# Two-layer modulated block with MLA, sliding-window and differential attention

A Trainium2 kernel in Tile, and a series of changes to it. Each change is traced through the code, then its result is given.

The kernel runs two layers over 512 tokens of width 1024, keeping activations transposed and splitting fp32 operands into high and low parts that `mm3` multiplies in three matmuls. Most weights arrive by DMA in `wr` tiles, ACT with DVE or GpSimd splits them, PE accumulates in PSUM, and the three attention branches are merged under tanh gates before `out_phase`. The next layer's modulation is computed by the generator `mod_late`, whose steps are interleaved with other work through `some` and `bg_step`. Each tag of a pool is a fixed number of slots, such as two for `wr` and eight each for `u` and `big`, given out in the order of first writes and freed after a tile's last reader. The framework derives the semaphores from the tile accesses, and `behind` adds issue-order edges on single engines.

## The inputs

The reference program's inputs, by name, type and shape:

~~~text
x: float32 [1, 512, 1024]
c: float32 [1, 1024]
w_ada: float32 [2, 1024, 3072]
b_ada: float32 [2, 3072]
g_pre: float32 [2, 1024]
g_post: float32 [2, 1024]
w_in: float32 [2, 1024, 7328]
g_q: float32 [2, 256]
w_uq: float32 [2, 256, 768]
g_kv: float32 [2, 128]
w_ukv: float32 [2, 128, 1024]
sink: float32 [2, 8]
lam_q1: float32 [2, 64]
lam_k1: float32 [2, 64]
lam_q2: float32 [2, 64]
lam_k2: float32 [2, 64]
g_sub: float32 [2, 128]
w_o_mla: float32 [2, 512, 1024]
w_o_swa: float32 [2, 512, 1024]
w_o_diff: float32 [2, 512, 1024]
w_out: float32 [2, 1024, 1024]
rel_bias: float32 [32, 12]
~~~

## The kernel

This version passes the check below. Parts that the changes do not touch are left out, as marked.

~~~python
import math
from contextlib import ExitStack, contextmanager, nullcontext
import numpy as np
import concourse.bass as bass
import concourse.tile as tile
from concourse import mybir
from concourse._compat import with_exitstack
from concourse.masks import make_identity
F32 = mybir.dt.float32
F32R = mybir.dt.float32r
AF = mybir.ActivationFunctionType
ALU = mybir.AluOpType
AX = mybir.AxisListType
P = 128
S = 512
D = 1024
KT = D // P
NT = S // P
DEPTH = 2
EPS = 1e-6
NEG = -1e30
C_MLA = 0
N_MLA = 416
C_ZA = 416
C_QB = 928
C_KB = 1440
C_VB = 1568
C_ZB = 1696
C_QC = 2208
C_KC = 2720
C_VC = 3232
C_ZC = 3744
C_G = 4256
PR_SHIFT = 0
PR_SCALE = 8
PR_GPRE = 16
PR_GQ = 48
PR_GKV = 52
PR_GSUB = 54
PR_ROWS = 56
PR_STEP = {PR_SHIFT: 32, PR_SCALE: 32, PR_GPRE: 8, PR_GQ: 2, PR_GKV: 1, PR_GSUB: 1}
@with_exitstack
def hybrid_kernel(ctx, tc, x, c, w_ada, b_ada, g_pre, g_post, w_in, g_q, w_uq, g_kv, w_ukv,
# ... lines 44 to 46 left out
    sb = ctx.enter_context(tc.tile_pool(name="sb", bufs=1))
    ps = ctx.enter_context(tc.tile_pool(name="ps", bufs=1, space=bass.MemoryType.PSUM))
    dr = ctx.enter_context(tc.tile_pool(name="dr", bufs=1, space=bass.MemoryType.DRAM))
    pe, act, dve, pool, sp = nc.tensor, nc.scalar, nc.vector, nc.gpsimd, nc.sync
    count = [0]
    BUFS = dict(wr=2, wh=3, wl=3, big=8, op=12, u=8, zz=4, o=4, p=2, pt=6, tf=2, ta=2, x5=2)
    def T(tag, shape, dt=F32, bufs=None):
        count[0] += 1
        return sb.tile(shape, dt, tag=tag, name=f"{tag}_{count[0]}",
                       bufs=bufs or BUFS.get(tag, 1))
    def stat(n):
        return T("st", [P, n], F32, 24)
    PB = dict(dn=2, pj=1, av=1, sc=2, tr=2)
    def Q(tag):
        count[0] += 1
        return ps.tile([P, S], F32, tag=tag, name=f"ps_{tag}_{count[0]}", bufs=PB[tag])
    def f(ap):
        return ap.bitcast(F32)
    def act_copy(out_, in_, scale=1.0):
        return act.activation(out=out_, in_=in_, func=AF.Copy, scale=scale)
    def sub(out_, a, b, eng=None):
        return (eng or dve).tensor_tensor(out=out_, in0=a, in1=b, op=ALU.subtract)
    def mm3(o, ah, al, bh, bl, start, stop):
        pe.matmul(o, ah, bh, start=start, stop=False)
        pe.matmul(o, ah, bl, start=False, stop=False)
        pe.matmul(o, al, bh, start=False, stop=stop)
    fence = []
    @contextmanager
    def behind(*ins):
        with ExitStack() as es:
            for i in ins or fence:
                es.enter_context(tc.issue_after(i.ins))
            yield
    units = []
    def wunit(parts, big=False):
        raw = T("wr", [P, 1024])
        h = T("big" if big else "wh", [P, 1024], F32R)
# ... lines 84 to 95 left out
    WOFF = [100]
# ... lines 97 to 112 left out
    x1d = dr.tile([S, D], F32, tag="x1d", name="x1d")
# ... lines 114 to 116 left out
    def mod_load(l, j, n, tags):
        tags = iter(tags)
        res = []
        for which in range(2):
            raws = [T(next(tags), [P, KT // n, n * P]) for _ in range(n)]
            for i, raw in enumerate(raws):
                loads.append(sp.dma_start(out=raw, in_=w_ada[l].rearrange("(p k) b -> p k b", k=KT)
                             [:, i * (KT // n):(i + 1) * (KT // n),
                              which * D + j * P:which * D + (j + n) * P]))
            res.append([raws[k * n // KT][:, k % (KT // n)] for k in range(KT)])
        return res
    xt0 = [T("big", [P, D]) for _ in range(NT)]
    sp.dma_start(out=cT, in_=c.rearrange("b (p k) -> p (b k)", k=KT))
    src0 = mod_load(0, 0, 1, ("wh", "wl"))
    prm = [T("tf", [P, P]) for _ in range(2)]
    sp.dma_start(out=prm[0][0:16, :], in_=b_ada[0, 0:2 * D].rearrange("(a b) -> a b", b=P))
    sp.dma_start(out=prm[0][16:32, :], in_=g_pre.rearrange("l (a b) -> (l a) b", b=P))
    for k, src, n in ((PR_GQ, g_q, 2), (PR_GKV, g_kv, 1), (PR_GSUB, g_sub, 1)):
        pool.dma_start(out=prm[1][k - 32:k - 32 + n * DEPTH, :],
                       in_=src.rearrange("l (a b) -> (l a) b", b=P))
# ... lines 137 to 140 left out
    for i, n in enumerate((32, PR_ROWS - 32)):
# ... lines 142 to 144 left out
        dve.tensor_copy(out=prT[i], in_=prps[:, 0:n])
    def par(l, k, i=0, n=1):
        lo = k + l * PR_STEP[k] + i
        return prT[lo // 32][:, lo % 32:lo % 32 + n]
    th = stat(KT)
    act.activation(out=th, in_=cT, func=AF.Tanh, scale=0.5)
    dve.scalar_tensor_tensor(out=cact, in0=th, scalar=1.0, in1=cT, op0=ALU.add, op1=ALU.mult)
    dve.tensor_scalar(out=cact, in0=cact, scalar1=0.5, scalar2=None, op0=ALU.mult)
    stts, amuls, sums = [], [], []
    def mod_chunk(l, j, n, srcs, on_pe):
        pst = Q("tr")
# ... lines 156 to 165 left out
        for k in range(KT):
            for which, src, acc in accs:
                with behind(*(stts if k < 4 else amuls)[-1:]) if stts else nullcontext():
                    if k == 0:
                        end = dve.tensor_scalar(out=acc, in0=src[0], scalar1=cact[:, 0:1],
                                                scalar2=None, op0=ALU.mult)
                    else:
                        end = dve.scalar_tensor_tensor(out=acc, in0=src[k],
                                                       scalar=cact[:, k:k + 1], in1=acc,
# ... lines 175 to 181 left out
        dve.tensor_tensor(out=ashf[l][:, js], in0=pst[:, 0:n],
                          in1=par(l, PR_SHIFT, j, n), op=ALU.add)
        dve.scalar_tensor_tensor(out=amul[l][:, js], in0=pst[:, n:2 * n], scalar=1.0,
                                 in1=par(l, PR_SCALE, j, n),
                                 op0=ALU.add, op1=ALU.add)
        end = dve.tensor_tensor(out=amul[l][:, js], in0=amul[l][:, js],
                          in1=par(l, PR_GPRE, j, n), op=ALU.mult)
        sums.append(mm)
        amuls.append(end)
    def mod_rows(l, which):
        acc = T("big", [P, D])
        for k in range(KT):
            raw = T("wr", [P, 1024])
            sp.dma_start(out=raw, in_=w_ada[l].rearrange("(p k) b -> p k b", k=KT)
                         [:, k, which * D:(which + 1) * D])
            if k == 0:
                dve.tensor_scalar(out=acc, in0=raw, scalar1=cact[:, 0:1], scalar2=None,
                                  op0=ALU.mult)
            else:
                dve.scalar_tensor_tensor(out=acc, in0=raw, scalar=cact[:, k:k + 1], in1=acc,
                                         op0=ALU.mult, op1=ALU.add)
            yield acc
    def mod_late(l):
        for q in range(4):
            which, j = q // 2, 4 * (q % 2)
            acc = T("u" if q < 2 else "big", [P, S])
            for k in range(0, KT, 2):
                raw = T("wr", [P, 2, S])
                sp.dma_start(out=raw, in_=w_ada[l].rearrange("(p k) b -> p k b", k=KT)
                             [:, k:k + 2, q * S:(q + 1) * S])
                if k == 0:
                    dve.tensor_scalar(out=acc, in0=raw[:, 0], scalar1=cact[:, 0:1],
                                      scalar2=None, op0=ALU.mult)
                for i in range(k == 0, 2):
                    dve.scalar_tensor_tensor(out=acc, in0=raw[:, i],
                                             scalar=cact[:, k + i:k + i + 1], in1=acc,
                                             op0=ALU.mult, op1=ALU.add)
                yield
            pst = Q("dn")
            for i in range(4):
                pe.matmul(pst[:, i:i + 1], acc[:, i * P:(i + 1) * P], ones[:, 0:1],
                          start=True, stop=True)
            js = slice(j, j + 4)
            if which == 0:
                dve.tensor_tensor(out=ashf[l][:, js], in0=pst[:, 0:4],
                                  in1=par(l, PR_SHIFT, j, 4), op=ALU.add)
            else:
                dve.scalar_tensor_tensor(out=amul[l][:, js], in0=pst[:, 0:4], scalar=1.0,
                                         in1=par(l, PR_SCALE, j, 4),
                                         op0=ALU.add, op1=ALU.add)
                dve.tensor_tensor(out=amul[l][:, js], in0=amul[l][:, js],
                                  in1=par(l, PR_GPRE, j, 4), op=ALU.mult)
    bg = []
    gate_acc = [None]
    def background(l, late):
        yield from late
        for a in mod_rows(l, 2):
            yield
        gate_acc[0] = a
    def bg_step(n=1):
        for _ in range(n):
            if bg and next(bg[0], bg) is bg:
                bg.clear()
    def gate_rows(l):
# ... lines 246 to 248 left out
        for hf in range(2):
            lo = hf * S
            g = T("x5", [P, 896])
            sp.dma_start(out=g[:, :S], in_=b_ada[l:l + 1, 2 * D + lo:2 * D + lo + S]
                         .broadcast_to([P, S]))
            gp = T("tf", [P, S])
            sp.dma_start(out=gp, in_=g_post[l:l + 1, lo:lo + S].broadcast_to([P, S]))
            pg = Q("sc")
            ah = T("pt", [P, S], F32R)
            al = T("pt", [P, S], F32R)
            act_copy(ah, acc[:, lo:lo + S])
            sub(al, acc[:, lo:lo + S], f(ah))
            pe.matmul(pg, onesr, ah, start=True, stop=False)
            pe.matmul(pg, onesr, al, start=False, stop=True)
# ... lines 263 to 266 left out
    def rms_cols(ssq, n, cols):
        ms = stat(cols)
        rs = stat(cols)
        for i in range(cols):
            dve.tensor_scalar(out=ms[:, i:i + 1], in0=ssq[:, i:i + 1], scalar1=1.0 / n[i],
                              scalar2=EPS, op0=ALU.mult, op1=ALU.add)
        pool.tensor_tensor(out=rs, in0=ms, in1=mhalf[:, 0:cols], op=ALU.pow)
        return rs
    def rms_of(ms, eps):
        me, rs = stat(1), stat(1)
        dve.tensor_scalar(out=me, in0=ms, scalar1=eps, scalar2=None, op0=ALU.add)
        pool.tensor_tensor(out=rs, in0=me, in1=mhalf[:, 0:1], op=ALU.pow)
        return rs
    def normed(xt):
        xn = T("big", [P, D])
        ms = stat(1)
        act.activation(out=xn, in_=xt, func=AF.Square, scale=D ** -0.5, accum_out=ms)
        rs = rms_of(ms, EPS)
        dve.tensor_scalar(out=xn, in0=xt, scalar1=rs[:, 0:1], scalar2=None, op0=ALU.mult)
        return xn
    def new_hT():
        return T("hTh", [P, KT, S], F32R), T("hTl", [P, KT, S], F32R)
    ZK = 3
    AT = {0: (0,), 1: (1,), 2: (2,), 4: (3,)}
    CH = [(1, 1, ("wh", "wl"), (1,)),
          (2, 2, ("wh", "wl", "big", "big"), ()), (4, 2, ("big",) * 4, ()),
          (6, 2, ("big",) * 4, ())]
    def layer0_input():
        hh, hl = new_hT()
# ... lines 296 to 302 left out
        for j in range(1, KT):
            act_copy(xT[j], trs[j])
        acc = acc4(True)
        zp = [Q("dn"), Q("dn"), Q("tr")]
        ws = mla_in_weights(0)
        for j in range(KT):
# ... lines 309 to 312 left out
            sp.dma_start(out=zr, in_=w_in[0][j * P:(j + 1) * P, C_ZA:C_ZA + ZK * P])
            act_copy(zh[:, 0:ZK * P], zr)
            sub(zl[:, 0:ZK * P], zr, f(zh[:, 0:ZK * P]), pool)
            for i in AT.get(j, ()):
                mod_chunk(0, *CH[i][0:2], mod_load(0, *CH[i][0:3]), CH[i][3])
            act.activation(out=xT[j], in_=xT[j] if j else trs[0], func=AF.Identity,
                           scale=amul[0][:, j:j + 1], bias=ashf[0][:, j:j + 1])
            act_copy(hh[:, j], xT[j])
            sub(hl[:, j], xT[j], f(hh[:, j]))
            mla_in_step(acc, w, j, hh, hl)
            with behind(sums[-1]) if j == 1 else nullcontext():
                for i in range(ZK):
                    cs_ = slice(i * P, (i + 1) * P)
                    mm3(zp[i], zh[:, cs_], zl[:, cs_], hh[:, j], hl[:, j], j == 0, j == KT - 1)
        return hh, hl, acc, [silu_of(T("zz", [P, S]), z) for z in zp]
    def boundary_tok(l, t, xt, hh, hl):
        xn = normed(xt)
        for hf in range(2):
# ... lines 331 to 335 left out
            for k in range(4):
                j = hf * 4 + k
                if hf == 0:
                    dve.tensor_scalar(out=hx[:, k], in0=tr[:, k * P:(k + 1) * P],
                                      scalar1=amul[l][:, j:j + 1], scalar2=ashf[l][:, j:j + 1],
                                      op0=ALU.mult, op1=ALU.add)
                else:
                    act.activation(out=hx[:, k], in_=tr[:, k * P:(k + 1) * P], func=AF.Identity,
                                   scale=amul[l][:, j:j + 1], bias=ashf[l][:, j:j + 1])
            dh = hh[:, hf * 4:hf * 4 + 4, t * P:(t + 1) * P]
            dl = hl[:, hf * 4:hf * 4 + 4, t * P:(t + 1) * P]
            ia = act_copy(dh, hx)
            iv = sub(dl, hx, f(dh))
        return ia, iv
# ... lines 350 to 355 left out
    def setup_small():
        sp.dma_start(out=rk, in_=rope_k.rearrange("(t p) c -> p t c", p=P))
        sp.dma_start(out=rq, in_=rope_q)
        sp.dma_start(out=sinkt[:, 0:DEPTH * 8], in_=sink.rearrange("(o l) h -> o (l h)", o=1).broadcast_to([P, DEPTH * 8]))
        for l in range(DEPTH):
            li = 0.8 - 0.6 * math.exp(-0.3 * l)
            lt = T("tf", [P, 4, 64])
            for i, src in enumerate((lam_q1, lam_k1, lam_q2, lam_k2)):
                sp.dma_start(out=lt[:, i], in_=src[l:l + 1, :].broadcast_to([P, 64]))
            e = stat(2)
            for i in range(2):
                dve.tensor_tensor(out=lt[:, 2 * i], in0=lt[:, 2 * i], in1=lt[:, 2 * i + 1],
                                  op=ALU.mult)
                dve.tensor_reduce(out=e[:, i:i + 1], in_=lt[:, 2 * i], axis=AX.X, op=ALU.add)
            act.activation(out=e, in_=e, func=AF.Exp)
            nl = lamc[:, 2 * l:2 * l + 1]
            dve.tensor_scalar(out=nl, in0=e[:, 1:2], scalar1=e[:, 0:1], scalar2=-li,
                              op0=ALU.subtract, op1=ALU.add)
            lam_neg.append(nl)
            gs = lamc[:, 2 * l + 1:2 * l + 2]
            dve.tensor_scalar(out=gs, in0=par(l, PR_GSUB), scalar1=0.5 * (1.0 - li), scalar2=None,
                              op0=ALU.mult)
            gsub.append(gs)
    def setup_bias():
        oh = T("wr", [P, 1024])
        sp.dma_start(out=oh[0:33, 0:1023], in_=onehot)
        rb = T("rb", [P, 12])
        sp.dma_start(out=rb[0:32, :], in_=rel_bias)
        dve.memset(rb[32:33, 0:8], 1.0)
        dve.memset(rb[32:33, 8:12], 0.0)
        bt = T("wr", [P, 1024])
        for lo, hi in ((0, 512), (512, 1023)):
            pb = Q("dn")
            pe.matmul(pb[0:12, 0:hi - lo], rb[0:33, :], oh[0:33, lo:hi], start=True, stop=True)
            dve.tensor_copy(out=bt[0:12, lo:hi], in_=pb[0:12, 0:hi - lo])
        bd = dr.tile([12, 1024], F32, tag="bd", name="bd")
        sp.dma_start(out=bd[:, 0:1023], in_=bt[0:12, 0:1023])
        for h in range(8):
            at = yield
            d2 = dr.tile([P, 512], F32, tag=f"bs{h}", name=f"bs{h}")
            with behind(at):
                sp.dma_start(out=d2[:, 0:511], in_=bd[h:h + 1, 256:767].broadcast_to([P, 511]))
            bias_s.append(d2)
        for h in range(4):
            at = yield
            d2 = dr.tile([P, 1024], F32, tag=f"bq{h}", name=f"bq{h}")
            with behind(at):
                sp.dma_start(out=d2[:, 0:1023], in_=bd[8 + h:9 + h, 0:1023].broadcast_to([P, 1023]))
            bias_d.append(d2)
    def skewed(d2, pitch, n):
        a = d2[0:1, :]
        return bass.AP(tensor=a.tensor, offset=a.offset + 127, ap=[[pitch, P], [1, n]])
    def softmax_tail(p_, s_, n):
        rr = stat(n)
        dve.reciprocal(out=rr, in_=s_)
        return rr
    def proj_T(l, col, hh, hl):
        wh, wl = wunit([(0, 1024, w_in[l][:, col:col + P].rearrange("(k p) c -> p k c", p=P), KT)])
        acc = Q("dn")
        for k in range(KT):
            mm3(acc, wh[:, k * P:(k + 1) * P], wl[:, k * P:(k + 1) * P], hh[:, k], hl[:, k],
                k == 0, k == KT - 1)
        return acc
    def silu_z(l, col, hh, hl):
        zz = T("zz", [P, S])
        z = proj_T(l, col, hh, hl)
        return silu_of(zz, z)
    def silu_of(zz, z):
        act.activation(out=zz, in_=z, func=AF.Tanh, scale=0.5)
        dve.scalar_tensor_tensor(out=zz, in0=zz, scalar=1.0, in1=z, op0=ALU.add, op1=ALU.mult)
        return zz
    def split_u(o):
        uh = T("u", [P, S], F32R)
        ul = T("u", [P, S], F32R)
        act_copy(uh, o)
        sub(ul, o, f(uh))
        return uh, ul
    def gate_tanh(l, b, j, hh, hl):
        g = proj_T(l, C_G + b * D + j * P, hh, hl)
        t = T("tf", [P, S])
        act.activation(out=t, in_=g, func=AF.Tanh, scale=0.5)
        return t
    early = {}
    NB_EARLY = 6
    NC_LATE = 3
    FN = 1
    MPOS = (5, 6, 7, 8, 9, 10, 11, 12)
    ZBS = 1
    def gates_early(l, hh, hl, some):
        for j in range(NB_EARLY):
            d = dr.tile([P, S], F32, tag=f"gb{l}_{j}", name=f"gb{l}_{j}", bufs=1)
            early[l, 1, j] = d
            t = gate_tanh(l, 1, j, hh, hl)
            act.dma_start(out=d, in_=t)
            some(j)
        for j in range(NC_LATE, KT):
            d = dr.tile([P, S], F32, tag=f"gc{l}_{j}", name=f"gc{l}_{j}", bufs=1)
            early[l, 2, j] = d
            t = gate_tanh(l, 2, j, hh, hl)
            act.dma_start(out=d, in_=t)
            some(8 + j)
    def gates_late(l, hh, hl):
        t4 = T("p", [P, 4, S])
        for j in range(4):
            if (l, 2, j) in early:
                sp.dma_start(out=t4[:, j], in_=early[l, 2, j])
            else:
                g = proj_T(l, C_G + 2 * D + j * P, hh, hl)
                act.activation(out=t4[:, j], in_=g, func=AF.Tanh, scale=0.5)
        return t4
    def merge_steps(l, b, w_o, u, hh, hl, m, res, t4=None):
        last = b == 2
        for j in range(KT):
# ... lines 469 to 476 left out
            elif (l, b, j) in early:
                t = T("tf", [P, S])
                sp.dma_start(out=t, in_=early[l, b, j])
            else:
                t = gate_tanh(l, b, j, hh, hl)
            if j % 2 == 0:
                wh, wl = wunit([(0, 1024, w_o[l][:, j * P:(j + 2) * P]
                                 .rearrange("(k p) c -> p k c", p=P), 4)])
            if b == 0 and j % 2 == 0:
                m.append(T("big", [P, 2, S]))
            if last:
                mh = T("op", [P, S], F32R)
                ml = T("op" if j < 4 else "pt", [P, S], F32R)
            o = Q("dn")
            for k in range(4):
                lo = k * 256 + (j % 2) * P
                mm3(o, wh[:, lo:lo + P], wl[:, lo:lo + P], u[k][0], u[k][1], k == 0, k == 3)
            if b == 0:
                dve.scalar_tensor_tensor(out=m[j // 2][:, j % 2], in0=t, scalar=1.0, in1=o,
                                         op0=ALU.add, op1=ALU.mult)
            else:
                mj = m[j // 2][:, j % 2]
                dve.scalar_tensor_tensor(out=t, in0=t, scalar=1.0, in1=o,
                                         op0=ALU.add, op1=ALU.mult)
                if last:
                    pool.tensor_tensor(out=t, in0=t, in1=mj, op=ALU.add)
                    act_copy(mh, t, 0.5)
                    dve.scalar_tensor_tensor(out=ml, in0=t, scalar=0.5, in1=f(mh),
                                             op0=ALU.mult, op1=ALU.subtract)
                    res.append((mh, ml))
                else:
                    dve.tensor_tensor(out=mj, in0=mj, in1=t, op=ALU.add)
            yield
    def merge(*args, t4=None):
        res = []
        for _ in merge_steps(*args, res, t4):
            pass
        return res
    def mla_in_weights(l):
        wts = []
        for k in range(0, KT, 2):
            raw = T("wr", [P, 1024])
            rv = raw[:, :2 * N_MLA].rearrange("p (k c) -> p k c", k=2)
            sp.dma_start(out=rv, in_=w_in[l][k * P:(k + 2) * P, C_MLA:C_MLA + N_MLA]
                         .rearrange("(k p) c -> p k c", p=P))
            if k % 4 == 0:
                lt = T("p", [P, 4, S], F32R)
            for i in range(2):
                h = T("u", [P, S], F32R)
                lw = lt[:, k % 4 + i]
                act_copy(h[:, :N_MLA], rv[:, i])
                sub(lw[:, :N_MLA], rv[:, i], f(h[:, :N_MLA]), pool if l == 0 else dve)
                wts.append((h, lw))
            yield wts[k]
            yield wts[k + 1]
    def acc4(first):
        return [Q("sc" if first else "dn") for _ in range(2)] + [Q("pj"), Q("av")]
    def mla_in_step(acc, w, k, hh, hl):
        for t in range(NT):
            mm3(acc[t][:, :N_MLA], hh[:, k, t * P:(t + 1) * P], hl[:, k, t * P:(t + 1) * P],
                w[0][:, :N_MLA], w[1][:, :N_MLA], k == 0, k == KT - 1)
    def mla_inputs(l, acc, rest):
        cl = [T("big", [P, 2, S], F32R) for _ in range(3)]
        kp = T("kp", [P, S], F32R)
        for t in range(NT):
            a = acc[t]
            cn = T('ta' if t < 2 else 'pt', [P, S])
            ssq = stat(2)
            act.activation(out=cn[:, 0:256], in_=a[:, 0:256], func=AF.Square,
                           accum_out=ssq[:, 0:1])
            act.activation(out=cn[:, 256:384], in_=a[:, 256:384], func=AF.Square,
                           accum_out=ssq[:, 1:2])
            rs = rms_cols(ssq, [256, 128], 2)
            act_copy(cn[:, 0:256], a[:, 0:256], rs[:, 0:1])
            act_copy(cn[:, 256:384], a[:, 256:384], rs[:, 1:2])
            ro = T("ro", [P, 96], F32, 2)
            dve.tensor_tensor(out=ro[:, 0:32], in0=a[:, 384:416], in1=rk[:, t, 0:32], op=ALU.mult)
            dve.tensor_tensor(out=ro[:, 32:48], in0=a[:, 400:416], in1=rk[:, t, 32:48],
                              op=ALU.mult)
            dve.tensor_tensor(out=ro[:, 48:64], in0=a[:, 384:400], in1=rk[:, t, 48:64],
                              op=ALU.mult)
            for i in range(2):
                dve.tensor_tensor(out=cn[:, 384 + 32 * i:416 + 32 * i], in0=ro[:, 0:32],
                                  in1=ro[:, 32:64], op=ALU.add)
            tr = Q("tr")
            for i in range(3):
                pe.transpose(tr[:, i * P:(i + 1) * P], cn[:, i * P:(i + 1) * P], ident)
            ins = pe.transpose(tr[0:64, 384:512], cn[:, 384:448], ident)
            if rest:
                rest(t, ins)
            ts_ = slice(t * P, (t + 1) * P)
            for i in range(3):
                act_copy(cl[i][:, 0, ts_], tr[:, i * P:(i + 1) * P])
                sub(cl[i][:, 1, ts_], tr[:, i * P:(i + 1) * P], f(cl[i][:, 0, ts_]))
            act_copy(kp[0:64, ts_], tr[0:64, 384:512])
            sub(kp[64:128, ts_], tr[0:64, 384:512], f(kp[0:64, ts_]))
        return cl, kp
    def mla_v(l, cl):
        raw = T("wr", [P, 1024])
        h = T("wh", [P, 1024], F32R)
        sp.dma_start(out=raw, in_=w_ukv[l])
        rv = raw.rearrange("p (h b) -> p h b", h=8)[:, :, 64:128]
        hv = h[:, 0:512].rearrange("p (h b) -> p h b", h=8)
        lv = h[:, 512:1024].rearrange("p (h b) -> p h b", h=8)
        with behind():
            act_copy(hv, rv, par(l, PR_GKV))
            dve.scalar_tensor_tensor(out=lv, in0=rv, scalar=par(l, PR_GKV), in1=f(hv),
                                     op0=ALU.mult, op1=ALU.subtract)
        v = []
        for t in range(NT):
            a = Q("sc")
            ts_ = slice(t * P, (t + 1) * P)
            mm3(a, cl[2][:, 0, ts_], cl[2][:, 1, ts_], h[:, 0:512], h[:, 512:1024], True, True)
            vt = T("big", [P, 8, P], F32R)
            av = a.rearrange("p (h b) -> p h b", h=8)
            act_copy(vt[:, :, 0:64], av)
            sub(vt[:, :, 64:128], av, f(vt[:, :, 0:64]))
            v.append(vt)
        return v
    def mla_pair_weights(l, p, tag="pt"):
        raw = T(tag, [P, S])
        qraw = raw[:, 0:384].rearrange("p (k c) -> p k c", k=2)
        kraw = T(tag, [P, S])[:, 0:256]
        with behind(loads[-2]) if l == 0 else nullcontext():
            sp.dma_start(out=qraw, in_=w_uq[l][:, p * 192:(p + 1) * 192]
                         .rearrange("(k p) c -> p k c", p=P))
            sp.dma_start(out=kraw, in_=w_ukv[l][:, p * 256:(p + 1) * 256])
        h = T("x5", [P, 2, 640], F32R)
        with behind():
            for k in range(2):
                src = raw[:, k * 192:(k + 1) * 192].rearrange("p (h c) -> p h c", h=2)
                hv = h[:, 0, k * 256:(k + 1) * 256].rearrange("p (h c) -> p h c", h=2)
                lv = h[:, 1, k * 256:(k + 1) * 256].rearrange("p (h c) -> p h c", h=2)
                g = par(l, PR_GQ, k)
                for dst, s0, n in ((0, 0, 96), (96, 80, 16), (112, 64, 16)):
                    act_copy(hv[:, :, dst:dst + n], src[:, :, s0:s0 + n], g)
                    dve.scalar_tensor_tensor(out=lv[:, :, dst:dst + n], in0=src[:, :, s0:s0 + n],
                                             scalar=g, in1=f(hv[:, :, dst:dst + n]),
                                             op0=ALU.mult, op1=ALU.subtract)
            src = kraw.rearrange("p (h c) -> p h c", h=2)[:, :, 0:64]
            hv = h[:, 0, 512:640].rearrange("p (h c) -> p h c", h=2)
            lv = h[:, 1, 512:640].rearrange("p (h c) -> p h c", h=2)
            g = par(l, PR_GKV)
            act_copy(hv, src, g)
            dve.scalar_tensor_tensor(out=lv, in0=src, scalar=g, in1=f(hv),
                                     op0=ALU.mult, op1=ALU.subtract)
        return h
    def pipelined(first, second, n):
        prev = first(0)
        for i in range(n):
            nxt = first(i + 1) if i + 1 < n else None
            second(i, prev)
            prev = nxt
    def transposed_block(blocks):
        tr = Q("tr")
        for i, b in enumerate(blocks):
            pe.transpose(tr[:, i * P:(i + 1) * P], b, ident)
        ph = T("pt", [P, S], F32R)
        pl = T("pt", [P, S], F32R)
        act_copy(ph, tr)
        sub(pl, tr, f(ph))
        return ph, pl
    def av_step(av, v, ph, pl, first, last):
        if not last:
            pe.matmul(av, v, ph, start=first, stop=False)
            pe.matmul(av[0:64], v[:, 0:64], pl, start=False, stop=False)
        else:
            pe.matmul(av[0:64], v[:, 0:64], pl, start=False, stop=False)
            pe.matmul(av, v, ph, start=False, stop=True)
    def mla_attention(l, cl, kp, v, wts):
        o_all = []
        ks, qs = {}, {}
        def weights(p):
            if p < 4 and p not in wts:
                wts[p] = mla_pair_weights(l, p)
        def prep(h):
# ... lines 653 to 656 left out
            if i == 0:
# ... lines 658 to 660 left out
                for j in range(2):
                    kh, kl = ts[2 * j:2 * j + 2]
                    src = ka[j * 64:(j + 1) * 64]
                    act_copy(kh[0:64], src)
                    sub(kl[0:64], src, f(kh[0:64]))
                    dve.tensor_copy(out=kh[64:128], in_=f(kp[0:64]))
# ... lines 667 to 701 left out
        def second(h, pr):
            i = h % 2
            op = o_all[h // 2]
            av = Q("av")
            for kb in range(NT):
                ph, pl = transposed_block([pr[:, t, kb * P:(kb + 1) * P] for t in range(NT)])
                av_step(av, v[kb][:, h], ph, pl, kb == 0, kb == NT - 1)
            ol = T("ta", [P, S])
            act_copy(ol[0:64], av[64:128])
            dve.tensor_tensor(out=op[i * 64:(i + 1) * 64], in0=av[0:64], in1=ol[0:64], op=ALU.add)
# ... lines 712 to 715 left out
    def gate_u(o, zz):
        dve.scalar_tensor_tensor(out=o, in0=o, scalar=0.5, in1=zz, op0=ALU.mult, op1=ALU.mult)
        return split_u(o)
    def stack_q(l, col, hh, hl):
        qq = [T("op", [P, S], F32R) for _ in range(2)]
        src = proj_T(l, col, hh, hl)
        for i in range(2):
            q = qq[i]
            hi = slice(i * 64, i * 64 + 64)
            lo = slice(64 - i * 64, 128 - i * 64)
            act_copy(q[hi], src[hi], 0.125)
            dve.scalar_tensor_tensor(out=q[lo], in0=src[hi], scalar=0.125, in1=f(q[hi]),
                                     op0=ALU.mult, op1=ALU.subtract)
        return qq
    def stack_k(src, i, kh):
        hi = slice(i * 64, i * 64 + 64)
        lo = slice(64 - i * 64, 128 - i * 64)
        act_copy(kh[hi], src[hi])
        dve.tensor_copy(out=kh[lo], in_=f(kh[hi]))
        return kh
    def v_transposed(vp):
        vf = T("tf", [P, S])
        act_copy(vf, vp)
        tr = Q("pj")
        for t in range(NT):
            pe.transpose(tr[:, t * P:(t + 1) * P], vf[:, t * P:(t + 1) * P], ident)
        return tr
    def swa_kv(l, hh, hl):
        ts = [T("op", [P, S], F32R) for _ in range(4)]
        ka = proj_T(l, C_KB, hh, hl)
        kk = []
        for g in range(2):
            kh = stack_k(ka, g, ts[2 * g])
            kl = ts[2 * g + 1]
            hi = slice(g * 64, g * 64 + 64)
            lo = slice(64 - g * 64, 128 - g * 64)
            sub(kl[hi], ka[hi], f(kh[hi]))
            dve.tensor_copy(out=kl[lo], in_=f(kl[hi]))
            kk.append((kh, kl))
        vt = T("big", [P, 8, P], F32R)
        tr = v_transposed(proj_T(l, C_VB, hh, hl))
        src = tr.rearrange("p (t b) -> p t b", b=64)
        act_copy(vt[:, :, 0:64], src)
        sub(vt[:, :, 64:128], src, f(vt[:, :, 0:64]))
        return kk, vt
    def swa_q(l, hh, hl, some):
        qs = []
        for i in range(4):
            some(16 + i)
            qs += stack_q(l, C_QB + i * P, hh, hl)
        return qs
# ... lines 767 to 846 left out
    def diff_attention(l, hh, hl, fill):
# ... lines 848 to 901 left out
        for hd in range(2):
            ops[hd] = diff_qkv(l, hd, hh, hl)
        with tc.high_priority(offset=20):
            pr = first(0)
        for hd in range(4):
            zc[hd] = silu_z(l, C_ZC + hd * P, hh, hl)
            fill(FN)
            if hd + 1 < 4:
                with tc.high_priority(offset=20):
                    nxt = first(hd + 1)
            with tc.high_priority(offset=20):
                second(hd, pr)
            pr = nxt
# ... lines 915 to 917 left out
    def out_half(l, hf, mm):
        us = [wunit([(0, 1024, w_out[l][k * 256:(k + 1) * 256, hf * S:(hf + 1) * S]
                      .rearrange("(k p) c -> p k c", p=P), 2)], hf == 1 and k < 2) for k in range(4)]
        return us
    def out_phase(l, mm, gg, nhh, nhl):
# ... lines 923 to 942 left out
        us = out_half(l, 1, mm)
        ws = list(mla_in_weights(l + 1)) if nhh is not None else None
        for t in range(NT):
            ts_ = slice(t * P, (t + 1) * P)
            y, ms = ys[t]
            xt = T("big", [P, D])
            sp.dma_start(out=xt, in_=xin[l][t * P:(t + 1) * P, :])
            a = Q("dn")
# ... lines 951 to 966 left out
            if nhh is not None:
                ends = boundary_tok(l + 1, t, xt, nhh, nhl)
                if t == NT - 1:
                    fence[:] = ends
        return ws
    ZR = (1, 3, 5, 6, 8)
    def rest_of_layer(l, hh, hl, acc, za):
        rest = None
        if l == 0:
            fence[:] = [amuls[-1]]
            wh, wl = wunit([(0, 1024, w_in[l][:, C_ZA + 3 * P:C_ZA + 4 * P]
                             .rearrange("(k p) c -> p k c", p=P), KT)])
            z3 = Q("dn")
            def part(lo, hi):
                for k in range(lo, hi):
                    mm3(z3, wh[:, k * P:(k + 1) * P], wl[:, k * P:(k + 1) * P], hh[:, k],
                        hl[:, k], k == 0, k == KT - 1)
            def rest(t, ins):
                with behind(ins):
                    part(*ZR[t:t + 2])
                if t == NT - 1:
                    za.append(silu_of(T("zz", [P, S]), z3))
            part(0, ZR[0])
        else:
            za = za + [silu_z(l, C_ZA + i * P, hh, hl) for i in range(4)]
        if l == 0:
            fence[:] = [amuls[2]]
        wts = {0: mla_pair_weights(l, 0, "ta")}
        cl, kp = mla_inputs(l, acc, rest)
        v = mla_v(l, cl)
        if l == 0:
            fence.clear()
        oa = mla_attention(l, cl, kp, v, wts)
        tables = [setup_bias()] if l == 0 else []
        for t in tables:
            next(t)
        WOFF[0] = 4000
        fence.clear()
        late = mod_late(l + 1) if l + 1 < DEPTH else iter(())
        spread = [8]
        def table():
            if tables:
                try:
                    tables[0].send(units[-1])
                except StopIteration:
                    tables.clear()
        def some(at):
            table()
            if at in MPOS and spread[0] > 0:
                spread[0] -= 1
                next(late, None)
        gates_early(l, hh, hl, some)
        WOFF[0] = 2000
        kk, vb = swa_kv(l, hh, hl)
        qs = swa_q(l, hh, hl, some)
        while spread[0] > 0:
            some(MPOS[0])
        for _ in range(12):
            table()
        ua = [gate_u(oa[i], za[i]) for i in range(4)]
        m = []
        ob = swa_attention(l, qs, kk, vb)
        bg[:] = [background(l, late)]
        zb = []
        for i in range(4):
            zb.append(silu_z(l, C_ZB + i * P, hh, hl))
            bg_step(ZBS)
        ub = [gate_u(ob[i], zb[i]) for i in range(4)]
        merge(l, 0, w_o_mla, ua, hh, hl, m)
        mb = merge_steps(l, 1, w_o_swa, ub, hh, hl, m, None)
        od = diff_attention(l, hh, hl, lambda n: [next(mb) for _ in range(n)])
        for _ in mb:
            pass
        t4 = gates_late(l, hh, hl)
        gg = gate_rows(l)
        return merge(l, 2, w_o_diff, od, hh, hl, m, t4=t4), gg
    hh, hl, acc, za = layer0_input()
    with behind(loads[-1]):
        setup_small()
    for l in range(DEPTH):
        if l > 0:
# ... lines 1048 to 1051 left out
        mm, gg = rest_of_layer(l, hh, hl, acc, za)
        hh, hl = new_hT() if l + 1 < DEPTH else (None, None)
        ws = out_phase(l, mm, gg, hh, hl)
_INS = ['x', 'c', 'w_ada', 'b_ada', 'g_pre', 'g_post', 'w_in', 'g_q', 'w_uq', 'g_kv', 'w_ukv',
        'sink', 'lam_q1', 'lam_k1', 'lam_q2', 'lam_k2', 'g_sub', 'w_o_mla', 'w_o_swa', 'w_o_diff',
        'w_out', 'rel_bias']
def _bucket(rel):
    n = abs(rel)
    if n < 8:
        b = n
    else:
        b = 8 + sum(n >= e for e in (12, 16, 23, 32, 46, 64, 91))
    return b + (16 if rel > 0 else 0)
def _constants():
    inv = np.float32(10000.0) ** (-np.arange(0, 32, 2, dtype=np.float32) / np.float32(32))
# ... lines 1067 to 1075 left out
    rq = (rq * scale).astype(np.float32)
    oh = np.zeros((33, 1023), np.float32)
    for i in range(1023):
        rel = i - 511
        oh[_bucket(rel), i] = 1.0
        if abs(rel) > 128:
            oh[32, i] = NEG
    return rq, rk, oh
def kernel(**inputs):
    import concourse.bacc as _bacc
# ... lines 1086 to 1088 left out
    def add(name, a):
        a = np.ascontiguousarray(a)
        arrays[f"in_{name}"] = a
        args.append(nc.dram_tensor(f"in_{name}", a.shape, mybir.dt.from_np(a.dtype),
                                   kind="ExternalInput").ap())
    for name in _INS:
        a = np.asarray(inputs[name])
        add(name, a[0] if name == 'x' else a)
    for name, a in zip(('rope_q', 'rope_k', 'onehot'), _constants()):
        add(name, a)
    o = nc.dram_tensor("out_x", (S, D), F32, kind="ExternalOutput").ap()
    args.append(o)
    with tile.TileContext(nc, schedule_with_timeline_sim=True) as tc:
        hybrid_kernel(tc, *args)
    res = _run(nc, [arrays], core_ids=[0])
    return res.results[0]["out_x"].reshape(1, S, D)
~~~

## The check

Each version is built for the chip and then run in the instruction-level simulator with its race detector on. The run must end, and the outputs must be finite and agree with the reference within bounds. A version can fail by a data race (a PSUM bank conflict among them), a semaphore race, a deadlock, NaN or inf, wrong values, a read of memory that it has not written, or a refusal by the build. The simulator fills memory that was never written with NaN and refuses most reads of bytes that still belong to an earlier tile. Tile gives a tile its slot at its first write; tiles of one tag take their slots in the order in which the code first writes them, while other ready work may be reordered; a deadlock over slots is found when the kernel is built.

## Change 1, to the kernel above

~~~diff
--- before.py
+++ after.py
@@ -204,7 +204,7 @@
     def mod_late(l):
         for q in range(4):
             which, j = q // 2, 4 * (q % 2)
-            acc = T("u" if q < 2 else "big", [P, S])
+            acc = T("big", [P, S])
             for k in range(0, KT, 2):
                 raw = T("wr", [P, 2, S])
                 sp.dma_start(out=raw, in_=w_ada[l].rearrange("(p k) b -> p k b", k=KT)
@@ -377,13 +377,13 @@
                               op0=ALU.mult)
             gsub.append(gs)
     def setup_bias():
-        oh = T("wr", [P, 1024])
+        room = T("p", [P, NT, S]).rearrange("p (a b) c -> p a (b c)", a=2)
+        oh, bt = room[:, 0], room[:, 1]
         sp.dma_start(out=oh[0:33, 0:1023], in_=onehot)
         rb = T("rb", [P, 12])
         sp.dma_start(out=rb[0:32, :], in_=rel_bias)
         dve.memset(rb[32:33, 0:8], 1.0)
         dve.memset(rb[32:33, 8:12], 0.0)
-        bt = T("wr", [P, 1024])
         for lo, hi in ((0, 512), (512, 1023)):
             pb = Q("dn")
             pe.matmul(pb[0:12, 0:hi - lo], rb[0:33, :], oh[0:33, lo:hi], start=True, stop=True)
@@ -439,7 +439,7 @@
     NB_EARLY = 6
     NC_LATE = 3
     FN = 1
-    MPOS = (5, 6, 7, 8, 9, 10, 11, 12)
+    MPOS = ()
     ZBS = 1
     def gates_early(l, hh, hl, some):
         for j in range(NB_EARLY):
@@ -1019,8 +1019,6 @@
         WOFF[0] = 2000
         kk, vb = swa_kv(l, hh, hl)
         qs = swa_q(l, hh, hl, some)
-        while spread[0] > 0:
-            some(MPOS[0])
         for _ in range(12):
             table()
         ua = [gate_u(oa[i], za[i]) for i in range(4)]
~~~

The change moves every `acc` of `mod_late` to tag `big`, puts `oh` and `bt` in one `p` tile, empties `MPOS`, and drops the loop that finished the spread steps. Two things are to be checked: whether each `acc` gets a `big` slot without waiting on work that needs the `wr` slots of its `raw` tiles, and whether `room` gets and frees a `p` slot between its neighbours' uses.

With `MPOS = ()`, `some` calls only `table()`, so the `bg_step` after `zb[0]` writes the first `acc`. Ahead of it in `big`, which has eight slots, stand three `cl` and four `vt` tiles read by `mla_attention`, and the `vt` of `swa_kv` read by `swa_attention`. Both calls come before the first `raw`, so their releases need no `wr` tile behind it. Each `raw` is read by `dve` operations into an `acc` that has its slot, so both `wr` slots turn over. `merge` adds four `m` tiles. The `pst` matmuls read one `acc` before the next is written, so one `acc` and the `m` tiles make five of eight, and the kernel above already holds one such `acc` in `big` there. `yield from late` comes before `mod_rows`, and `gate_rows(l)` before `out_phase`, so the writes of `ashf` and `amul` still come ahead of `boundary_tok` in the code.

`room` holds 2048 values per partition, and its view gives `oh` and `bt` 1024 columns each for 1023 used. The two `lt` tiles of `mla_in_weights` have their readers in `mla_in_step`, earlier in the code. The onehot load, two matmuls, two copies and the store to `bd` all precede the first `at = yield`. The twelve table loads read `bd`, so the store's completion frees the `p` slot without later work.

Verdict: it passes the check.

Result: the version passed the check.

## Change 2, to the kernel above

~~~diff
--- before.py
+++ after.py
@@ -204,7 +204,7 @@
     def mod_late(l):
         for q in range(4):
             which, j = q // 2, 4 * (q % 2)
-            acc = T("u" if q < 2 else "big", [P, S])
+            acc = T("big", [P, S])
             for k in range(0, KT, 2):
                 raw = T("wr", [P, 2, S])
                 sp.dma_start(out=raw, in_=w_ada[l].rearrange("(p k) b -> p k b", k=KT)
@@ -1019,8 +1019,6 @@
         WOFF[0] = 2000
         kk, vb = swa_kv(l, hh, hl)
         qs = swa_q(l, hh, hl, some)
-        while spread[0] > 0:
-            some(MPOS[0])
         for _ in range(12):
             table()
         ua = [gate_u(oa[i], za[i]) for i in range(4)]
~~~

The change gives every `acc` of `mod_late` the tag `big` and removes the loop that ran the remaining spread steps before `ua` is formed. Two things are to be checked: whether each `acc`, now possibly live across `swa_attention` and the merges, leaves `big` enough slots for them to proceed, and whether the steps left to `background` all write `ashf` and `amul` before `boundary_tok` reads them.

`some` receives 0 to 5, 11 to 15 and 16 to 19, and `MPOS` matches 5, 11 and 12. Three of the four steps of the first `acc` therefore precede `swa_attention`, and it stays live until the `pst` matmuls after `zb[1]`. When it is first written, three `cl` and four `vt` tiles stand ahead in `big`, so it fits as the eighth. `mla_attention`, traced earlier, frees those seven, and the `vt` of `swa_kv` takes one. Each `acc` is read by its `pst` matmuls before the next is written, so the four `m` tiles of `merge` and one `acc` make five of eight. Every `raw` has a reader that can run, and both `wr` slots turn over.

`late` is one generator, so `background` resumes it at the fourth step. `yield from late` stands before `mod_rows(l, 2)`, and `gate_acc[0] = a` publishes the row accumulator only after both. `gate_rows(l)`, which splits that accumulator, precedes `out_phase`, which calls `boundary_tok`. The writes of `ashf` and `amul` thus come first in the code, and the tracked tile dependencies make the reads wait.

Verdict: it passes the check.

Result: the version passed the check.

## Change 3, on top of change 2

~~~diff
--- before.py
+++ after.py
@@ -204,7 +204,7 @@
     def mod_late(l):
         for q in range(4):
             which, j = q // 2, 4 * (q % 2)
-            acc = T("big", [P, S])
+            acc = T("u" if q < 2 else "big", [P, S])
             for k in range(0, KT, 2):
                 raw = T("wr", [P, 2, S])
                 sp.dma_start(out=raw, in_=w_ada[l].rearrange("(p k) b -> p k b", k=KT)
~~~

The change gives the first two `acc` tiles of `mod_late` the tag `u` again, while the loop that finished the spread steps before `ua` stays removed. Two things are to be checked: whether an `acc` first written after the `ua` tiles gets a `u` slot without holding `wr` slots that `merge` needs, and whether the remaining steps write `ashf` and `amul` before `boundary_tok` reads them.

`some` matches `MPOS` at 5, 11 and 12, so three of the four steps of the first `acc` precede `ua`. The four `gate_u` calls then write eight `u` tiles through `split_u`, and `u` has eight slots. The first `acc` leaves after its `pst` matmuls, so all eight `ua` tiles get in. Their readers are the `mm3` calls of `merge(l, 0, w_o_mla, ua, hh, hl, m)`.

The `bg_step` after `zb[0]` is step four, and the one after `zb[1]` begins the second `acc`. Its `raw` fills one of two `wr` slots, but `acc` finds no `u` slot. The weight tile of `zb[2]` passes through the other slot, which the next step's `raw` then fills. Now `wunit` for `zb[3]` waits for `wr`. Both `raw` tiles wait for DVE operations into `acc`, `acc` waits for `merge`, and the `wunit` tiles of `merge_steps` come after that of `zb[3]`. The circle is closed.

`yield from late` still places the writes of `ashf` and `amul` ahead of `mod_rows` in the code, but those left lie behind the stuck `acc`.

Verdict: it deadlocks.

Result: the version deadlocked.

~~~text
DeadlockException: Deadlock detected!
Tile wr_726_3174 (needed by I-3177, InstDMACopy from kernel.py::91) is waiting for a slot of tag 'wr' of pool 'sb' (bufs=2); all of that tag's slots are held by wr_718_3131, wr_724_3169.
Tile u_717_3130 (needed by I-3133, InstTensorScalarPtr from kernel.py::213) is waiting for a slot of tag 'u' of pool 'sb' (bufs=8); all of that tag's slots are held by u_533_2437, u_534_2438, u_535_2442, u_536_2443, u_537_2447, u_538_2448, u_539_2452, u_540_2453.
Tile x5_986_4428 (needed by I-4429, InstDMACopy from kernel.py::853) is waiting for a slot of tag 'x5' of pool 'sb' (bufs=2); all of that tag's slots are held by x5_863_3945, x5_904_4092.
If the tiles on a line above must be live at the same time, raise bufs= for their tag or give some of them another tag.
[cut]
~~~

## Change 4, on top of change 2

~~~diff
--- before.py
+++ after.py
@@ -204,7 +204,7 @@
     def mod_late(l):
         for q in range(4):
             which, j = q // 2, 4 * (q % 2)
-            acc = T("big", [P, S])
+            acc = T("u" if q < 2 else "big", [P, S])
             for k in range(0, KT, 2):
                 raw = T("wr", [P, 2, S])
                 sp.dma_start(out=raw, in_=w_ada[l].rearrange("(p k) b -> p k b", k=KT)
@@ -439,7 +439,7 @@
     NB_EARLY = 6
     NC_LATE = 3
     FN = 1
-    MPOS = (5, 6, 7, 8, 9, 10, 11, 12)
+    MPOS = ()
     ZBS = 1
     def gates_early(l, hh, hl, some):
         for j in range(NB_EARLY):
~~~

The change tags the first two `acc` tiles of `mod_late` as `u` and empties `MPOS`, so that `background` takes all the steps of `mod_late`. Two things are to be checked: whether `background` completes `ashf` and `amul` before `boundary_tok` reads them, and whether each `u` `acc` gets its slot from the `ua` tiles without its `raw` tiles keeping `wr` from the work that releases them.

`background` starts with `yield from late`, then runs `mod_rows(l, 2)`, and `gate_acc[0] = a` comes last. `gate_rows(l)` stands before `out_phase` and its `boundary_tok`. The writes of `ashf` and `amul` are therefore ahead of their reads in the code, and this order is right.

With `MPOS = ()` no step of `late` runs inside `some`. The four `gate_u` calls write eight `u` tiles first and hold all eight slots until the last trip of `merge(l, 0, w_o_mla, ua, hh, hl, m)`. The `bg_step` after `zb[0]` loads a `raw` into one of two `wr` slots, and the `tensor_scalar` that would read it needs a `u` slot for `acc`. The weight tile of `zb[1]` passes through the other `wr` slot, and the step after it loads the second `raw` there, whose reader also writes `acc`.

`wunit` for `zb[2]` now finds both `wr` slots held. The weight tiles of `merge_steps` are first written after it, so `merge` cannot read its weights, `ua` keeps its eight slots, `acc` never starts, and neither `raw` is freed.

Verdict: it deadlocks.

Result: the version deadlocked.

~~~text
DeadlockException: Deadlock detected!
Tile u_706_3073 (needed by I-3076, InstTensorScalarPtr from kernel.py::213) is waiting for a slot of tag 'u' of pool 'sb' (bufs=8); all of that tag's slots are held by u_529_2424, u_530_2425, u_531_2429, u_532_2430, u_533_2434, u_534_2435, u_535_2439, u_536_2440.
Tile wr_715_3117 (needed by I-3120, InstDMACopy from kernel.py::91) is waiting for a slot of tag 'wr' of pool 'sb' (bufs=2); all of that tag's slots are held by wr_707_3074, wr_713_3112.
Tile x5_983_4419 (needed by I-4420, InstDMACopy from kernel.py::853) is waiting for a slot of tag 'x5' of pool 'sb' (bufs=2); all of that tag's slots are held by x5_858_3928, x5_901_4083.
If the tiles on a line above must be live at the same time, raise bufs= for their tag or give some of them another tag.
[cut]
~~~
